# A change to a kernel

A Trainium2 kernel in Tile. Each change is traced through the code before it is run; then its result is given, and at the end why.

## The inputs

From the reference program:

~~~python
D_MODEL = 1024
BATCH = 1
SEQ = 1024
DEPTH = 2
GRID_W = 64
CTX_LEN = 256
N_MIXERS = 2
EPS = 1e-6
D_RNN = 1024
RG_BLOCKS = 8
RG_BLOCK = D_RNN // RG_BLOCKS
CONV_W = 4
CONV_LEFT = 2
RG_C = 8.0
DA_HEADS = 8
DA_HEAD_DIM = D_MODEL // DA_HEADS // 2
ROPE_THETA = 10000.0
Q_BLOCK = 128
N_EXPERTS = 32
N_GROUPS = 4
EXPERTS_PER_GROUP = N_EXPERTS // N_GROUPS
TOP_K = 2
D_EXPERT = 512
MOE_BLOCK = 128
kernel_name = 'hybrid_rglru_diffattn_groupmoe_block'
_drawn_inputs = setup_inputs
def setup_inputs(seed: int = 0) -> dict:
    key = jax.random.key(seed)
    ks = iter(jax.random.split(key, 40))
    f32 = jnp.float32
    nrm = lambda shape, sc: jax.random.normal(next(ks), shape, f32) * sc
    n_rg = (DEPTH + N_MIXERS - 1) // N_MIXERS
    n_da = DEPTH // N_MIXERS
    D = D_MODEL
    a8 = jax.random.uniform(next(ks), (n_rg, 2, D_RNN), f32, 0.9, 0.999)
    p = a8 ** (1.0 / RG_C)
    rg_lambda = jnp.log(p) - jnp.log1p(-p)
    return {
        'x': nrm((BATCH, SEQ, D), 1.0),
        'c': nrm((BATCH, D), 1.0),
        'ctx': nrm((BATCH, CTX_LEN, D), 1.0),
        'c_ctx': nrm((D,), 1.0),
        'w_mod': nrm((DEPTH, D, 6 * D), 0.5 * D ** -0.5),
        'b_mod': nrm((DEPTH, 6 * D), 0.02),
        'norm1_g': 1.0 + nrm((DEPTH, D), 0.05),
        'norm2_g': 1.0 + nrm((DEPTH, D), 0.05),
        'rg_w_in': nrm((n_rg, D, 2 * D_RNN), D ** -0.5),
        'rg_conv_w': nrm((n_rg, CONV_W, D_RNN), CONV_W ** -0.5),
        'rg_conv_b': nrm((n_rg, D_RNN), 0.02),
        'rg_gate_a_w': nrm((n_rg, 2, RG_BLOCKS, RG_BLOCK, RG_BLOCK), RG_BLOCK ** -0.5),
        'rg_gate_a_b': nrm((n_rg, 2, D_RNN), 0.02),
        'rg_gate_x_w': nrm((n_rg, 2, RG_BLOCKS, RG_BLOCK, RG_BLOCK), RG_BLOCK ** -0.5),
        'rg_gate_x_b': nrm((n_rg, 2, D_RNN), 0.02),
        'rg_lambda': rg_lambda,
        'rg_w_out': nrm((n_rg, D_RNN, D), D_RNN ** -0.5),
        'da_w_qkv': nrm((n_da, D, 3 * D), D ** -0.5),
        'da_lambda': nrm((n_da, 4, DA_HEAD_DIM), 0.1),
        'da_subln_g': 1.0 + nrm((n_da, 2 * DA_HEAD_DIM), 0.05),
        'da_w_o': nrm((n_da, D, D), D ** -0.5),
        'router_w': nrm((D, N_EXPERTS), D ** -0.5),
        'router_bias': nrm((N_EXPERTS,), 0.01),
        'moe_w_gate': nrm((DEPTH, N_EXPERTS, D, D_EXPERT), D ** -0.5),
        'moe_w_up': nrm((DEPTH, N_EXPERTS, D, D_EXPERT), D ** -0.5),
        'moe_w_down': nrm((DEPTH, N_EXPERTS, D_EXPERT, D), D_EXPERT ** -0.5),
        'final_g': 1.0 + nrm((D,), 0.05),
    }
def setup_inputs(seed=0):
    import zlib
    import numpy as np
    out = dict(_drawn_inputs(seed))
    spreads = {}
    factors = {'rg_gate_a_b': 6.961, 'rg_gate_x_b': 4.724, 'da_subln_g': 4.146}
    for name, (base, spread) in spreads.items():
        noise = np.random.default_rng([zlib.crc32(name.encode()), seed]).standard_normal(out[name].shape)
        drawn = base * np.exp(spread * noise) if base else spread * noise
        out[name] = __import__('jax').numpy.asarray(drawn.astype(out[name].dtype))
    for name, factor in factors.items():
        out[name] = (out[name] * factor).astype(out[name].dtype)
    return out
~~~

## The kernel

This version passes the check below. Parts that the changes do not touch are left out, as marked.

~~~python
import math
from contextlib import ExitStack
import numpy as np
import concourse.bass as bass
import concourse.tile as tile
from concourse import mybir
from concourse._compat import with_exitstack
from concourse.masks import make_identity
F32 = mybir.dt.float32
F32R = mybir.dt.float32r
I32 = mybir.dt.int32
AF = mybir.ActivationFunctionType
OP = mybir.AluOpType
AX = mybir.AxisListType
PSUM = bass.MemoryType.PSUM
DRAM = bass.MemoryType.DRAM
P = 128
D = 1024
KD = D // P
S = 1024
C = 256
T = S + C
E = 32
F = 512
KF = F // P
NB = 8
UL = 2 + C + 2 + S + 1
UO = UL - 3
XO = C + 2
EPS = 1e-6
BIG = 1.0e30
HEADS = 8
HD = 64
LAMBDA_INIT = 0.8 - 0.6 * math.exp(-0.3)
XT = S // P
TT = T // P
OOB = 1 << 20
def hi_lo(nc, hi, lo, src):
    nc.scalar.copy(hi, src)
    nc.vector.tensor_tensor(lo, src, hi.bitcast(F32), OP.subtract)
def mm3(nc, ps, lh, ll, rh, rl, start, stop):
    nc.tensor.matmul(ps, lh, rh, start=start, stop=False)
    nc.tensor.matmul(ps, ll, rh, start=False, stop=False)
    nc.tensor.matmul(ps, lh, rl, start=False, stop=stop)
@with_exitstack
def model(ctx, tc, A, out, dbg=None, stop=None):
    nc = tc.nc
    dbg = dbg or {}
    ctx.enter_context(tc.manual_schedule())
    def pool(name, bufs=1, side=None, space=None):
        kw = {}
        if space is not None:
            kw["space"] = space
        if side is not None:
            kw["side"] = side
        return tc.alloc_tile_pool(name=name, bufs=bufs, reuse_waits="tile" if space is not DRAM else "pool", **kw)
    dram = pool("dram", space=DRAM)
    modd = [dram.tile([2, 6 * D], F32, name=f"modd{l}") for l in range(2)]
    hsyd = dram.tile([D, T], F32, name="hsyd")
    xd = dram.tile([T, D], F32, name="xd")
    xe = dram.tile([S, D], F32, name="xe")
    od = dram.tile([S, D], F32, name="od")
    h2d = [dram.tile([T, D], F32, name="h2d0"), dram.tile([S, D], F32, name="h2d1")]
    yd = [dram.tile([2 * T, D], F32, name="yd0"), dram.tile([2 * S, D], F32, name="yd1")]
    slotd = [dram.tile([E * T, 3], I32, name="slotd0"), dram.tile([E * S, 3], I32, name="slotd1")]
    const = pool("const")
    ident = const.tile([P, P], F32, name="ident")
    make_identity(nc, ident)
    epst = const.tile([P, 1], F32, name="epst")
    nc.vector.memset(epst, EPS)
    vec = const.tile([P, 120], F32, name="vec")
    cs = const.tile([P, KD, 32], F32, name="cs")
    nc.vector.memset(cs, 0.0)
    crg = const.tile([P, 16], F32, name="crg")
    crn = const.tile([P, 16], F32, name="crn")
    htp = pool("ht", side="right")
    hth = htp.tile([P, KD, T], F32R, name="hth")
    htl = htp.tile([P, KD, T], F32R, name="htl")
    modp = pool("modp")
    rawp = pool("rawp")
    wsp = pool("wsp")
    pb = pool("pb")
    psA = pool("psA", space=PSUM)
    vrow = pb.tile([120, P], F32, name="vrow")
    empty = pb.tile([P, E * T // P, 3], I32, name="empty")
    nc.gpsimd.memset(empty[:, :, 0:2], OOB)
    nc.gpsimd.memset(empty[:, :, 2:3], 0)
    for l, n in ((0, T), (1, S)):
        nc.gpsimd.dma_start(slotd[l].rearrange("(p r) c -> p (r c)", p=P),
                            empty[:, 0:E * n // P, :].rearrange("p r c -> p (r c)"))
    nc.sync.dma_start(vrow[88:96, :], A["c"].rearrange("o (j p) -> (o j) p", p=P))
    nc.sync.dma_start(vrow[96:104, :], A["c_ctx"].rearrange("(j p) -> j p", p=P))
    nc.sync.dma_start(vrow[0:32, :], A["rg_conv_w"][0].rearrange("k (b p) -> (k b) p", p=P))
    nc.sync.dma_start(vrow[32:40, :], A["rg_conv_b"].rearrange("o (b p) -> (o b) p", p=P))
    nc.sync.dma_start(vrow[40:56, :], A["rg_gate_a_b"][0].rearrange("d (b p) -> (d b) p", p=P))
    nc.sync.dma_start(vrow[56:72, :], A["rg_gate_x_b"][0].rearrange("d (b p) -> (d b) p", p=P))
    nc.sync.dma_start(vrow[104:120, :], A["norm1_g"].rearrange("l (j p) -> (l j) p", p=P))
    nc.sync.dma_start(vrow[72:88, :], A["rg_lambda"][0].rearrange("d (b p) -> (d b) p", p=P))
    def mod_load(l, r, j):
        res = []
        for h in range(2):
            wm = modp.tile([P, 1024], F32, name="wm", bufs=4)
            c0 = r * 2048 + h * 1024
            nc.sync.dma_start(wm, A["w_mod"][l].rearrange("(j p) n -> p j n", p=P)[:, j, c0:c0 + 1024])
            res.append(wm)
        return res
    bmod = modp.tile([P, 512], F32, name="bmod")
    nc.vector.memset(bmod, 0.0)
    def mod_bias(l, r):
        for v in range(2):
            for g in range(4):
                nc.sync.dma_start(bmod[32 * g + v:32 * g + v + 1, :],
                                  A["b_mod"][l:l + 1, r * 2048 + g * 512:r * 2048 + (g + 1) * 512])
# ... lines 114 to 124 left out
    def mod_cols(l, mt, ps):
        for cc in range(4):
            nc.tensor.transpose(ps[:, cc * P:(cc + 1) * P], mt[:, cc * P:(cc + 1) * P], ident)
# ... lines 128 to 132 left out
    def mod_steps(l, r, pspool, tag, bufs=1):
        mod_bias(l, r)
        ps = pspool.tile([P, 512], F32, name="mps", tag=tag, bufs=bufs)
# ... lines 136 to 147 left out
    def rsqrt_mean(pl, dst, sums, n, tag="rs", width=D):
# ... lines 149 to 158 left out
    nc.tensor.transpose(vps[:, :120], vrow, ident[:120, :120])
# ... lines 160 to 163 left out
    for _ in mod_steps(0, 0, psA, "mod", 2):
# ... lines 165 to 171 left out
    nc.scalar.activation(t0, t0, AF.Exp, scale=-1.0)
# ... lines 173 to 185 left out
    def src_tok(t):
        return A["ctx"][0, t * P:(t + 1) * P, :] if t < 2 else A["x"][0, (t - 2) * P:(t - 1) * P, :]
    def bcast_mod(dst, l, v, ch, n=D):
        nc.sync.dma_start(dst, modd[l][v, ch * D:ch * D + n].partition_broadcast(P))
    def mod_rows(pl, l, v, ch_shift, ch_scale, gname, tag, gt=None):
        g = pl.tile([P, D], F32, name=f"g{tag}")
        s = pl.tile([P, D], F32, name=f"s{tag}")
        if gt is None:
            gt = pl.tile([P, D], F32, name=f"n{gname}")
            nc.sync.dma_start(gt, A[gname][l].partition_broadcast(P))
# ... lines 196 to 199 left out
    raws = {}
    def w_raw(key, src):
        raw = rawp.tile([P, KD, P], F32, name="raw", bufs=2)
        nc.sync.dma_start(raw, src)
        raws[key] = raw
    ws = {}
    def w_split(key):
        raw = raws.pop(key)
        wh = wsp.tile([P, KD, P], F32R, name="wh", bufs=2)
        wl = wsp.tile([P, KD, P], F32R, name="wl", bufs=2)
        hi_lo(nc, wh, wl, raw)
        ws[key] = (wh, wl)
    win = A["rg_w_in"][0].rearrange("(j p) n -> p j n", p=P)
    def load_u(b):
        w_raw(("u", b), win[:, :, D + b * P:D + (b + 1) * P])
    def load_y(b):
        w_raw(("y", b), win[:, :, b * P:(b + 1) * P])
    def load_g(b):
        gr = pcp.tile([P, 4, P], F32, name="gr", bufs=1)
        nc.sync.dma_start(gr[:, 0:2, :], A["rg_gate_a_w"][0, :, b].rearrange("d k j -> k d j"))
        nc.sync.dma_start(gr[:, 2:4, :], A["rg_gate_x_w"][0, :, b].rearrange("d k j -> k d j"))
        raws[("g", b)] = gr
    def split_g(b):
        gr = raws.pop(("g", b))
# ... lines 224 to 230 left out
    def transpose_tile(dst_ps, src):
        for j in range(KD):
            nc.tensor.transpose(dst_ps[:, j, :], src[:, j * P:(j + 1) * P], ident)
    xn = {}
    ht_ps = {}
    def b_load(t):
        xt = pb.tile([P, D], F32, name="xt", bufs=6)
        nc.sync.dma_start(xt, src_tok(t))
        xn[t] = xt
    def b_norm(t):
        xt = xn[t]
        sq = pb.tile([P, D], F32, name="sq")
# ... lines 243 to 247 left out
    def b_trans(t, pp, tag):
        pt = pp.tile([P, KD, P], F32, name="pt", tag=tag, bufs=2)
        transpose_tile(pt, xn.pop(t))
        ht_ps[t] = pt
    def b_evac(t, l, v):
        pt = ht_ps.pop(t)
        h = pb.tile([P, KD, P], F32, name="hT", bufs=2)
        for j in range(KD):
            nc.scalar.activation(h[:, j, :], pt[:, j, :], AF.Identity, bias=mcol[l][:, v, j:j + 1],
                                 scale=mcol[l][:, v, 8 + j:9 + j])
# ... lines 258 to 262 left out
    def proj_piece(ps, w, piece):
        c0, n = piece
        wh, wl = w
        for j in range(KD):
            mm3(nc, ps[:, :n], wh[:, j, :], wl[:, j, :], hth[:, j, c0:c0 + n], htl[:, j, c0:c0 + n],
# ... lines 268 to 275 left out
    w0 = ws.pop(("u", 0))
# ... lines 277 to 294 left out
    pb.release()
# ... lines 296 to 307 left out
    psA.release()
    psC = pool("psC", space=PSUM)
    fillers = []
    def fill():
        while fillers:
# ... lines 313 to 315 left out
            except StopIteration:
                fillers.pop(0)
    def proj(key, tag, nb, evac):
        w = ws.pop(key)
        for i, pc in enumerate(PIECES):
            ps = psC.tile([P, 512], F32, name="ps_" + tag, tag=tag, bufs=nb)
# ... lines 322 to 335 left out
    def gates(b):
        uc, uh, ul = uts[b]
        gh, gl = ws.pop(("g", b))
        res = []
        for q in range(4):
# ... lines 341 to 343 left out
            for (c0, n) in GP:
                ps = psC.tile([P, 512], F32, name="ps_g", tag="g", bufs=3)
                mm3(nc, ps[:, :n], gh[:, q, :], gl[:, q, :], uh[:, c0:c0 + n], ul[:, c0:c0 + n], True, True)
                nc.scalar.activation(o[:, c0:c0 + n], ps[:, :n], AF.Sigmoid, bias=bias)
            res.append(o)
        return res
    def recur_a(b, gts):
        uc = uts.pop(b)[0]
        ts = []
        for d in range(2):
# ... lines 354 to 358 left out
            nc.scalar.activation(tt_, r, AF.Tanh, scale=crn[:, col])
            nc.scalar.activation(r, r, AF.Exp, scale=crg[:, col])
            nc.scalar.activation(qq, r, AF.Square)
            nc.vector.scalar_tensor_tensor(tt_, qq, 1.0, tt_, op0=OP.add, op1=OP.mult)
            ts.append(tt_)
# ... lines 364 to 382 left out
    def y_block(b):
        y = pcp.tile([P, T], F32, name="y")
# ... lines 385 to 388 left out
        hs = hss.pop(b)
        nc.vector.tensor_tensor(y[:, 0:C], y[:, 0:C], hs[:, 0:C], OP.mult)
        nc.vector.tensor_tensor(y[:, C:T], y[:, C:T], hs[:, XO:UO], OP.mult)
# ... lines 392 to 397 left out
    for rr in [(0, 1), (0, 2), (1, 0), (1, 1), (1, 2)]:
        fillers.append(mod_steps(*rr, psC, "mod"))
# ... lines 400 to 402 left out
            load_g(b + 1)
        if b + 2 < NB:
            load_u(b + 2)
        load_y(b)
        if nxt:
            proj(("u", b + 1), "u", 2, u_evac1)
            split_g(b + 1)
        if b + 2 < NB:
            w_split(("u", b + 2))
        gts = gates(b)
        if nxt:
            u_conv(b + 1)
        ra = recur_a(b, gts)
        if b > 0:
            y_block(b - 1)
        w_split(("y", b))
        hss[b] = recur_b(*ra)
    y_block(NB - 1)
    while fillers:
        fill()
    if "mod" in dbg:
        nc.gpsimd.dma_start(dbg["mod"], modd[0])
    if "hsy" in dbg:
        nc.gpsimd.dma_start(dbg["hsy"], hsyd)
    psC.release()
    pcp.release()
    htp.release()
    if stop == "c":
        for p_ in (wsp, rawp, modp, const, dram):
            p_.release()
        return
    wsp.release()
    rawp.release()
    modp.release()
    con2 = pool("con2")
    ones = con2.tile([P, P], F32, name="ones")
    nc.gpsimd.memset(ones, 1.0)
    upper = con2.tile([P, P], F32, name="upper")
    nc.gpsimd.affine_select(upper, ones, pattern=[[1, P]], compare_op=OP.is_gt, fill=0.0, base=0,
                            channel_multiplier=-1)
    spacer = con2.tile([1, 1], F32, name="spacer")
    ipart = con2.tile([P, 1], I32, name="ipart")
    nc.gpsimd.iota(ipart, pattern=[[0, 1]], base=0, channel_multiplier=1)
    ie_i = con2.tile([P, E], I32, name="ie_i")
    nc.gpsimd.iota(ie_i, pattern=[[1, E]], base=0, channel_multiplier=0)
    ie = con2.tile([P, E], F32, name="ie")
    nc.vector.tensor_scalar(ie, ie_i, 1.0 / 64.0, None, op0=OP.mult)
    rwt = con2.tile([P, KD, E], F32, name="rwt")
    nc.sync.dma_start(rwt, A["router_w"].rearrange("(j p) e -> p j e", p=P))
# ... lines 452 to 457 stand in the diff
        wl = wop.tile([P, KD, D], F32R, name="wol")
        pd = pool("pd")
        ps = pool("psD", space=PSUM)
        variants = sorted(set(v for _, v in order))
        for j in range(KD):
            raw = pd.tile([P, D], F32, name="woraw", bufs=2)
            nc.sync.dma_start(raw, w_src[j * P:(j + 1) * P, :])
            hi_lo(nc, wh[:, j, :], wl[:, j, :], raw)
        gt = pd.tile([P, D], F32, name="n2g")
        nc.sync.dma_start(gt, A["norm2_g"][l].partition_broadcast(P))
        rows = {}
        for v in variants:
            g1 = pd.tile([P, D], F32, name=f"gate{v}")
            bcast_mod(g1, l, v, 2)
            g2, s2, _ = mod_rows(pd, l, v, 3, 4, "norm2_g", f"m{v}", gt)
            rows[v] = (g1, g2, s2)
        macc = pd.tile([P, E], F32, name="macc")
        nc.vector.memset(macc, 0.0)
        st, xt, op_, h2s, lgs, scat, oh = {}, {}, {}, {}, {}, [], {}
        def load(i):
            t, v = order[i]
            xt[i] = pd.tile([P, D], F32, name="xres", bufs=2)
            nc.sync.dma_start(xt[i], x_src(t))
            st[i] = load_st(pd, ps, t)
        def matmuls(i):
            raw = st.pop(i)
            sh = pd.tile([P, KD, P], F32R, name="sth", bufs=2)
            sl = pd.tile([P, KD, P], F32R, name="stl", bufs=2)
            hi_lo(nc, sh, sl, raw)
            o = ps.tile([P, D], F32, name="o", bufs=2)
            for h in range(2):
                c = slice(h * 512, h * 512 + 512)
                for j in range(KD):
                    mm3(nc, o[:, c], sh[:, j, :], sl[:, j, :], wh[:, j, c], wl[:, j, c], j == 0, j == KD - 1)
            op_[i] = o
        def resid(i):
            t, v = order[i]
            g1, g2, s2 = rows[v]
            o, x = op_.pop(i), xt.pop(i)
            x1 = pd.tile([P, D], F32, name="x1", bufs=2)
            nc.vector.tensor_tensor(x1, o, g1, OP.mult)
            nc.vector.tensor_tensor(x1, x1, x, OP.add)
            nc.gpsimd.dma_start(x_dst(t), x1)
            sq = pd.tile([P, D], F32, name="sq2")
            ss = pd.tile([P, 1], F32, name="ss2", bufs=2)
            nc.scalar.activation(sq, x1, AF.Square, accum_out=ss)
            rstd = pd.tile([P, 1], F32, name="rstd2", bufs=2)
            rsqrt_mean(pd, rstd, ss, 1, "r2")
            h2 = pd.tile([P, D], F32, name="h2", bufs=2)
# ... lines 507 to 510 left out
        def router(i):
            h2 = h2s.pop(i)
# ... lines 513 to 517 left out
            for j in range(KD):
                nc.tensor.matmul(lg[:, :E], h2t[:, j, :], rwt[:, j, :], start=(j == 0), stop=(j == KD - 1))
            sc = pd.tile([P, E], F32, name="sc", bufs=2)
            nc.scalar.activation(sc, lg[:, :E], AF.Sigmoid)
            sm = pd.tile([P, E], F32, name="sm", bufs=2)
# ... lines 523 to 535 left out
            o01 = pd.tile([P, 2, E], F32, name="o01", bufs=2)
            tmp = pd.tile([P, E], F32, name="rtmp")
# ... lines 538 to 550 left out
            mt = pd.tile([P, E], F32, name="mtok", bufs=2)
            nc.vector.tensor_tensor(mt, o01[:, 0, :], o01[:, 1, :], OP.add)
            oh[i] = (o01, sel, mt)
        def slots(i):
            t, v = order[i]
            o01, sel, mt = oh.pop(i)
            rk = ps.tile([P, 512], F32, name="rk", bufs=1)
            nc.tensor.matmul(rk[:, :E], upper, mt, start=True, stop=False)
            nc.tensor.matmul(rk[:, :E], ones, macc, start=False, stop=True)
            tmp = pd.tile([P, E], F32, name="rtmp2")
            for k in range(2):
                nc.vector.scalar_tensor_tensor(tmp, o01[:, k, :], 1.0, rk[:, :E], op0=OP.mult, op1=OP.mult,
                                               accum_out=sel[:, 8 + k:9 + k])
            nc.vector.tensor_tensor(macc, macc, mt, OP.add)
            nc.vector.tensor_scalar(sel[:, 10:12], sel[:, 2:4], 64.0, None, op0=OP.mult)
            row = pd.tile([P, 2, 4], I32, name="row", bufs=3)
            nc.vector.scalar_tensor_tensor(row[:, :, 3], sel[:, 8:10], float(E), sel[:, 10:12], op0=OP.mult, op1=OP.add)
            for k in range(2):
                nc.vector.tensor_scalar(row[:, k, 0:1], ipart, t * P, None, op0=OP.add)
                nc.vector.tensor_scalar(row[:, k, 1:2], ipart, k * N + t * P, None, op0=OP.add)
            nc.vector.tensor_copy(row[:, :, 2].bitcast(F32), sel[:, 4:6])
            for k in range(2):
                nc.gpsimd.memset(spacer, 0.0)
                si = nc.gpsimd.indirect_dma_start(
                    out=slotd[l][0:E * N, :], out_offset=bass.IndirectOffsetOnAxis(ap=row[:, k, 3:4], axis=0),
                    in_=row[:, k, 0:3], in_offset=None)
                for o in scat:
                    tc.declare_no_dep(si.ins, o.ins, reason="slots of different tokens")
                scat.append(si)
        n = len(order)
        load(0)
        matmuls(0)
        for i in range(n):
            if i + 1 < n:
                load(i + 1)
                matmuls(i + 1)
            resid(i)
            if i > 0:
                slots(i - 1)
            router(i)
        slots(n - 1)
        ct = ps.tile([P, 512], F32, name="rk", bufs=1)
        nc.tensor.matmul(ct[:, :E], ones, macc, start=True, stop=True)
        nc.vector.tensor_scalar(nblk[l], ct[:, :E], 127.0, None, op0=OP.add)
        nc.vector.tensor_scalar(nblk[l], nblk[l], 7, None, op0=OP.arith_shift_right)
        ps.release()
        pd.release()
        wop.release()
    def st0(pl, ps, t):
        raw = pl.tile([P, KD, P], F32, name="straw", bufs=2)
        c0 = t * P + C if t < XT else (t - XT) * P
        nc.sync.dma_start(raw, hsyd.rearrange("(b p) t -> p b t", p=P)[:, :, c0:c0 + P])
        return raw
    def x_in(t):
        return A["x"][0, t * P:(t + 1) * P, :] if t < XT else A["ctx"][0, (t - XT) * P:(t - XT + 1) * P, :]
    post_mixer(0, T, [(t, 0 if t < XT else 1) for t in range(TT)], st0, A["rg_w_out"][0], x_in,
               lambda t: xd[t * P:(t + 1) * P, :])
    for nm, src in (("x1", xd), ("h2", h2d[0]), ("slots", slotd[0])):
        if nm in dbg and stop == "d":
            nc.gpsimd.dma_start(dbg[nm], src)
    if "nblk" in dbg:
        nc.gpsimd.dma_start(dbg["nblk"], nblk[0])
    if stop == "d":
# ... lines 614 to 624 stand in the diff
            nc.gpsimd.dma_start(tb, slotd[l][j * P * E:(j + 1) * P * E, :].rearrange("(p e) c -> p e c", e=E))
            tabs.append(tb)
# ... lines 627 to 698 stand in the diff
        def cols(tb, e):
            return tb[:, e, 0:1], tb[:, e, 1:2], tb[:, e, 2:3].bitcast(F32)
        def block(e, i, tb, ee):
# ... lines 702 to 737 stand in the diff
                block(e, i, tabs[1], e)
                with tc.If(nb > 2):
                    with tc.For_i(2, nb, 1) as j:
# ... lines 741 to 753 stand in the diff
        for p_ in (con2, const, dram):
            p_.release()
        return
    htp = pool("ht1", side="right")
    hth = htp.tile([P, KD, T], F32R, name="hth")
    htl = htp.tile([P, KD, T], F32R, name="htl")
    pa = pool("pa")
    pw = pool("pw")
    pe_ = pool("pe")
    psE = pool("psE", space=PSUM)
    wqkv = A["da_w_qkv"][0].rearrange("(j p) n -> p j n", p=P)
    qkvw = {}
    qraw = {}
    def qkv_load(h):
        for s_ in range(3):
            for k in range(2):
                raw = pw.tile([P, 4, P], F32, name="qraw", bufs=6)
                c0 = s_ * D + h * P
                nc.sync.dma_start(raw, wqkv[:, k * 4:(k + 1) * 4, c0:c0 + P])
                qraw[(h, s_, k)] = raw
    def qkv_split(h):
        wh = pw.tile([P, KD, 384], F32R, name="qwh", bufs=1)
        wl = pw.tile([P, KD, 384], F32R, name="qwl", bufs=1)
        for s_ in range(3):
            for k in range(2):
                sl = (slice(None), slice(k * 4, k * 4 + 4), slice(s_ * P, s_ * P + P))
                hi_lo(nc, wh[sl], wl[sl], qraw.pop((h, s_, k)))
        qkvw[h] = (wh, wl)
    cost = pa.tile([P, XT, HD], F32, name="cost")
    sint = pa.tile([P, XT, HD], F32, name="sint")
    nc.sync.dma_start(cost, A["rope_cos"].rearrange("(t p) d -> p t d", p=P))
    nc.sync.dma_start(sint, A["rope_sin"].rearrange("(t p) d -> p t d", p=P))
    nlam = pa.tile([P, 1], F32, name="nlam")
    ssq = con2.tile([P, XT, HEADS], F32, name="ssq")
    lv = pe_.tile([P, 4, HD], F32, name="lv")
    nc.sync.dma_start(lv, A["da_lambda"][0].rearrange("a d -> (a d)").partition_broadcast(P))
    lp = pe_.tile([P, 2, HD], F32, name="lp")
    ls = pe_.tile([P, 2], F32, name="ls")
    nc.vector.tensor_tensor(lp, lv[:, 0::2, :], lv[:, 1::2, :], OP.mult)
    nc.vector.tensor_reduce(ls, lp, AX.X, OP.add)
    nc.scalar.activation(ls, ls, AF.Exp)
    nc.vector.tensor_tensor(nlam, ls[:, 1:2], ls[:, 0:1], OP.subtract)
    nc.vector.tensor_scalar(nlam, nlam, -LAMBDA_INIT, None, op0=OP.add)
    KT, KL, KC, V = [], [], [], []
    def kv_tiles(pl, i):
        KT.append(pl.tile([P, 2, T], F32R, name=f"KT{i}"))
        KL.append(pl.tile([P, T], F32R, name=f"KL{i}"))
        KC.append(pl.tile([P, C], F32R, name=f"KC{i}"))
        V.append(pl.tile([P, TT, P], F32, name=f"V{i}"))
# ... lines 803 to 805 left out
    def qkv(h, t, pp, tag, nb):
        wh, wl = qkvw[h]
        c0, n = (0, 384) if t < XT else (P, 256)
        acc = pp.tile([P, 512], F32, name="qkv", tag=tag, bufs=nb)
        tc_ = slice(t * P, (t + 1) * P)
        for j in range(KD):
            mm3(nc, acc[:, :n], hth[:, j, tc_], htl[:, j, tc_], wh[:, j, c0:c0 + n], wl[:, j, c0:c0 + n],
# ... lines 813 to 831 left out
    def qk_t(h, t, pp, tag, nb):
        qk = QK.pop((h, t))
        b = h % 2
        pt = pp.tile([P, 4, P], F32, name="qkt", tag=tag, bufs=nb)
        tc_ = slice(t * P, (t + 1) * P)
        for i in range(0 if t < XT else 2, 4):
            nc.tensor.transpose(pt[:, i, :], qk[:, i, :, :].rearrange("p a d -> p (a d)"), ident)
# ... lines 839 to 852 left out
    for v in range(2):
        g = pe_.tile([P, D], F32, name=f"grow{v}")
        bcast_mod(g, 0, v, 5)
        grow.append(g)
# ... lines 857 to 859 left out
    def combine_load(l, pl, t, N):
        xt = pl.tile([P, D], F32, name="cx", bufs=2)
        y0 = pl.tile([P, D], F32, name="cy0", bufs=2)
        y1 = pl.tile([P, D], F32, name="cy1", bufs=2)
# ... lines 864 to 866 left out
        nc.sync.dma_start(y1, yd[l][N + t * P:N + (t + 1) * P, :])
# ... lines 868 to 885 left out
    def e_trans(t):
        pt = psE.tile([P, KD, P], F32, name="ept", bufs=2)
        xt, xn_, y1 = e_in.pop(t)
# ... lines 889 to 891 left out
    def e_evac(t):
        pt = hps.pop(t)
        v = 0 if t < XT else 1
        h = eh.pop(t).rearrange("p (j t) -> p j t", j=KD)
        for j in range(KD):
            nc.scalar.activation(h[:, j, :], pt[:, j, :], AF.Identity, bias=mcol[1][:, v, j:j + 1],
                                 scale=mcol[1][:, v, 8 + j:9 + j])
# ... lines 899 to 901 left out
    combine_load(0, pe_, 0, T)
    combine_load(0, pe_, 1, T)
    e_front(0)
    for t in range(TT):
        e_trans(t)
        if t + 2 < TT:
            combine_load(0, pe_, t + 2, T)
# ... lines 909 to 918 left out
    psE.release()
    pe_.release()
# ... lines 921 to 925 left out
    p1 = pf.tile([P, T], F32, name="p1")
    p2 = pf.tile([P, T], F32, name="p2")
    wT = pf.tile([P, TT, P], F32, name="wT")
    sc_ = psF.tile([P, 2, T], F32, name="sc")
# ... lines 930 to 932 left out
    def scores(h, i):
        b = h % 2
        qs = QS.pop((h, i))
        def piece(half, k, first):
            c0, n = SP[half][k]
            o = flat[:, half * T + c0:half * T + c0 + n]
            if not first and (half, k) == (0, 2):
                nc.tensor.matmul(o, qs[:, 0, :], KC[b], start=False, stop=True)
            elif first:
                nc.tensor.matmul(o, qs[:, half, :], KT[b][:, half, c0:c0 + n], start=True, stop=False)
            else:
                r = slice(half * HD, (half + 1) * HD)
                nc.tensor.matmul(o, qs[r, half, :], KL[b][r, c0:c0 + n], start=False, stop=True,
                                 tile_position=(half * HD, 0))
        for (half, k, first) in ((0, 0, 1), (0, 1, 1), (0, 2, 1), (0, 2, 0), (1, 0, 1), (1, 1, 1), (1, 2, 1),
                                 (0, 0, 0), (1, 0, 0), (0, 1, 0), (1, 1, 0), (1, 2, 0)):
            piece(half, k, first)
    def softmax(h, i):
        st = pf.tile([P, 8], F32, name="st", bufs=3)
        for half in range(2):
            nc.vector.tensor_reduce(st[:, half:half + 1], sc_[:, half, :], AX.X, OP.max)
            nc.vector.tensor_scalar(st[:, 2 + half:3 + half], st[:, half:half + 1], -0.125, None, op0=OP.mult)
        for half, p in ((0, p1), (1, p2)):
            nc.scalar.activation(p, sc_[:, half, :], AF.Exp, bias=st[:, 2 + half:3 + half], scale=0.125,
                                 accum_out=st[:, 4 + half:5 + half])
        stat[(h, i)] = st
    def weigh(h, i):
        st = stat[(h, i)]
        nc.vector.reciprocal(st[:, 6:8], st[:, 4:6])
        nc.vector.scalar_tensor_tensor(st[:, 0:1], st[:, 4:5], st[:, 7:8], nlam, op0=OP.mult, op1=OP.mult)
        nc.vector.scalar_tensor_tensor(p1, p2, st[:, 0:1], p1, op0=OP.mult, op1=OP.add)
    def w_t():
        for g in range(3):
            n = 4 if g < 2 else 2
            pt = psF.tile([P, 4, P], F32, name="wtp", tag="m", bufs=3)
            for j in range(n):
                k = g * 4 + j
                nc.tensor.transpose(pt[:, j, :], p1[:, k * P:(k + 1) * P], ident)
            nc.scalar.copy(wT[:, g * 4:g * 4 + n, :], pt[:, 0:n, :])
    def p_v(h, i):
        st = stat.pop((h, i))
        po = psF.tile([P, 512], F32, name="po", tag="m", bufs=3)
        for k in range(TT):
            nc.tensor.matmul(po[:, 0:P], wT[:, k, :], V[h % 2][:, k, :], start=(k == 0), stop=(k == TT - 1))
        ot = pf.tile([P, P], F32, name="ot", bufs=2)
        sq = pf.tile([P, P], F32, name="osq", bufs=1)
        nc.scalar.activation(ot, po[:, 0:P], AF.Copy, scale=st[:, 6:7])
        nc.scalar.activation(sq, ot, AF.Square, accum_out=ssq[:, i, h:h + 1])
        nc.gpsimd.dma_start(od[i * P:(i + 1) * P, h * P:(h + 1) * P], ot)
    steps = [(h, i) for h in range(HEADS) for i in range(XT)]
    todo = {0: [0, 1], 1: [2], 2: [3, 8], 3: [4], 4: [5], 5: [6, 9], 6: [7], 7: []}
    prev = None
    pend = []
    for (h, i) in steps:
        if i == 0 and h + 2 < HEADS:
            qkv_load(h + 2)
        scores(h, i)
        if prev is not None:
            w_t()
        softmax(h, i)
        if prev is not None:
            p_v(*prev)
        if h + 1 < HEADS:
            new = todo[i]
            for t in new:
                qkv(h + 1, t, psF, "m", 3)
            while pend:
                qk_t(*pend.pop(0), psF, "m", 3)
            pend += [(h + 1, t) for t in new]
            if i == XT - 1 and h + 2 < HEADS:
                qkv_split(h + 2)
        weigh(h, i)
        prev = (h, i)
    w_t()
    p_v(*prev)
    psF.release()
    pf.release()
    pw.release()
    pa.release()
    htp.release()
    if "o" in dbg:
        nc.gpsimd.dma_start(dbg["o"], od)
    sub = con2.tile([P, P], F32, name="sub")
    nc.sync.dma_start(sub, A["da_subln_g"][0].partition_broadcast(P))
    nc.vector.tensor_scalar(sub, sub, 1.0 - LAMBDA_INIT, None, op0=OP.mult)
    ors = con2.tile([P, XT * HEADS], F32, name="ors")
    rsqrt_mean(con2, ors, ssq.rearrange("p t h -> p (t h)"), XT * HEADS, "ors", P)
    def st1(pl, ps, t):
        raw = pl.tile([P, D], F32, name="oraw", bufs=2)
        nc.sync.dma_start(raw, od[t * P:(t + 1) * P, :])
        for h in range(HEADS):
            c = slice(h * P, (h + 1) * P)
            nc.vector.scalar_tensor_tensor(raw[:, c], raw[:, c], ors[:, t * HEADS + h:t * HEADS + h + 1], sub,
                                           op0=OP.mult, op1=OP.mult)
        pt = ps.tile([P, KD, P], F32, name="pt2", bufs=1)
        transpose_tile(pt, raw)
        return pt
    post_mixer(1, S, [(t, 0) for t in range(XT)], st1, A["da_w_o"][0], lambda t: xe[t * P:(t + 1) * P, :],
               lambda t: xd[t * P:(t + 1) * P, :])
    if "x1" in dbg and stop == "w":
        nc.gpsimd.dma_start(dbg["x1"], xd[0:S, :])
        nc.gpsimd.dma_start(dbg["h2"], h2d[1])
    if stop == "w":
# ... lines 1036 to 1042 stand in the diff
    fg = pz.tile([P, D], F32, name="fg")
    nc.sync.dma_start(fg, A["final_g"].partition_broadcast(P))
    combine_load(1, pz, 0, S)
    combine_load(1, pz, 1, S)
    for t in range(XT):
        if t + 2 < XT:
            combine_load(1, pz, t + 2, S)
        xt = combine(1, t, gz)
        ss = pz.tile([P, 1], F32, name="zss", bufs=2)
        nc.scalar.activation(e_in[t][1], xt, AF.Square, accum_out=ss)
        rstd = pz.tile([P, 1], F32, name="zrstd", bufs=2)
        rsqrt_mean(pz, rstd, ss, 1, "zr")
        ot = pz.tile([P, D], F32, name="zo", bufs=2)
        nc.vector.scalar_tensor_tensor(ot, xt, rstd, fg, op0=OP.mult, op1=OP.mult)
        nc.gpsimd.dma_start(out[0, t * P:(t + 1) * P, :], ot)
    pz.release()
    con2.release()
    const.release()
    dram.release()
def _consts():
    n_freq = HD // 4
    tok = np.arange(S)
    inv = (1.0 / (np.float32(10000.0) ** (np.arange(n_freq, dtype=np.float32) / np.float32(n_freq)))).astype(np.float32)
    pos = np.stack([tok // 64, tok % 64], -1).astype(np.float32)
    ang = pos[:, :, None] * inv
    ang = np.broadcast_to(ang[:, :, None, :], (S, 2, 2, n_freq)).astype(np.float32)
    sign = np.array([-1.0, 1.0], np.float32)[None, None, :, None]
    return {"rope_cos": np.cos(ang).astype(np.float32).reshape(S, HD),
            "rope_sin": (np.sin(ang) * sign).astype(np.float32).reshape(S, HD)}
_INS = ["x", "c", "ctx", "c_ctx", "w_mod", "b_mod", "norm1_g", "norm2_g", "rg_w_in", "rg_conv_w", "rg_conv_b",
        "rg_gate_a_w", "rg_gate_a_b", "rg_gate_x_w", "rg_gate_x_b", "rg_lambda", "rg_w_out", "da_w_qkv", "da_lambda",
        "da_subln_g", "da_w_o", "router_w", "router_bias", "moe_w_gate", "moe_w_up", "moe_w_down", "final_g"]
def kernel(**inputs):
    import concourse.bacc as _bacc
    from concourse.bass_utils import run_bass_kernel_spmd as _run
    nc = _bacc.Bacc("TRN2", target_bir_lowering=False, num_devices=1)
    arrays, aps = {}, {}
    data = {n: np.ascontiguousarray(inputs[n]) for n in _INS}
    data.update(_consts())
    for n, a in data.items():
        arrays[f"in_{n}_dram"] = a
        aps[n] = nc.dram_tensor(f"in_{n}_dram", a.shape, mybir.dt.from_np(a.dtype), kind="ExternalInput").ap()
    out = nc.dram_tensor("out_0_dram", (1, S, D), F32, kind="ExternalOutput").ap()
    with tile.TileContext(nc) as tc:
        model(tc, aps, out)
    r = _run(nc, [arrays], core_ids=[0])
    return r.results[0]["out_0_dram"]
~~~

## The check

Each version is built for the chip and then run in the instruction-level simulator with its race detector on. The run must end, and the outputs must be finite and agree with the reference within bounds. A version can fail by a data race, a semaphore race, a deadlock, NaN or inf, wrong values, a read of memory that it has not written, or a refusal by the build. The simulator fills memory that was never written with NaN and refuses most reads of bytes that still belong to an earlier tile. Tile gives a tile its slot at its first write; tiles of one tag take their slots in the order in which the code first writes them, while other ready work may be reordered; a deadlock over slots is found when the kernel is built.

## Change 1, to the kernel above

~~~diff
--- before.py
+++ after.py
@@ -452,6 +452,15 @@
     rbt = con2.tile([P, E], F32, name="rbt")
     nc.sync.dma_start(rbt, A["router_bias"].partition_broadcast(P))
     nblk = [con2.tile([P, E], I32, name=f"nblk{l}") for l in range(2)]
+    def w_chunk(l, mraw, e, c):
+        raw = mraw.tile([P, 4, F], F32, name="graw", bufs=5)
+        w = A["moe_w_gate" if c % 2 == 0 else "moe_w_up"][l]
+        r0 = (c // 2) * 512
+        nc.sync.dma_start(raw, w[e, r0:r0 + 512, :].rearrange("(p j) f -> p j f", p=P))
+        return raw
+    def w_first(l):
+        mraw = pool("mraw")
+        return mraw, {(0, c): w_chunk(l, mraw, 0, c) for c in range(4)}
     def post_mixer(l, N, order, load_st, w_src, x_src, x_dst, prep=None):
         wop = pool("wop", side="right")
         wh = wop.tile([P, KD, D], F32R, name="woh")
@@ -614,11 +623,11 @@
         for p_ in (con2, const, dram):
             p_.release()
         return
-    def moe(l, N):
+    def moe(l, N, mraw, first):
         gup = pool("gup", side="right")
         pm = pool("pm")
         ps = pool("psM", space=PSUM)
-        wg, wu, wd = A["moe_w_gate"][l], A["moe_w_up"][l], A["moe_w_down"][l]
+        wd = A["moe_w_down"][l]
         tabs = []
         for j in range(2):
             tb = pm.tile([P, E, 3], I32, name=f"tab{j}")
@@ -627,72 +636,72 @@
         xbs = [pm.tile([P, D], F32, name=f"xb{i}") for i in range(2)]
         for xb in xbs:
             nc.gpsimd.memset(xb, 0.0)
-        chunks = {}
-        raws = {}
-        def ch_load(e, c):
-            raw = pm.tile([P, 4, F], F32, name="graw", bufs=3)
-            w = wg if c % 2 == 0 else wu
-            r0 = (c // 2) * 512
-            nc.sync.dma_start(raw, w[e, r0:r0 + 512, :].rearrange("(j p) f -> p j f", p=P))
-            raws[(e, c)] = raw
-        def ch_split(e, c):
+        chunks, raws, downs = {}, dict(first), {}
+        def load(e, c):
+            if e >= E:
+                return
+            if c < 4:
+                raws[(e, c)] = w_chunk(l, mraw, e, c)
+            else:
+                wt = pm.tile([P, 2, D], F32, name="wd", bufs=3)
+                nc.sync.dma_start(wt, wd[e].rearrange("(p j) n -> p j n", p=P)[:, (c - 4) * 2:(c - 4) * 2 + 2, :])
+                downs[(e, c - 4)] = wt
+        def split(e, c):
+            if e >= E:
+                return
             raw = raws.pop((e, c))
             h = gup.tile([P, 4, F], F32R, name="gh", bufs=6)
             lo = gup.tile([P, 4, F], F32R, name="gl", bufs=6)
             hi_lo(nc, h, lo, raw)
             chunks[(e, c)] = (h, lo)
-        downs = {}
-        def d_load(e):
-            res = []
-            for h in range(2):
-                wt = pm.tile([P, KF, 512], F32, name="wd", bufs=3)
-                nc.sync.dma_start(wt, wd[e, :, h * 512:(h + 1) * 512].rearrange("(j p) n -> p j n", p=P))
-                res.append(wt)
-            downs[e] = res
         xhl = [(pm.tile([P, KD, P], F32R, name=f"xh{i}"), pm.tile([P, KD, P], F32R, name=f"xl{i}")) for i in range(2)]
         sg = pm.tile([P, F], F32, name="sg")
-        hm = pm.tile([P, F], F32, name="hm")
-        htt = [pm.tile([P, KF, P], F32, name=f"hts{i}") for i in range(2)]
+        hms = [pm.tile([P, F], F32, name=f"hm{i}") for i in range(2)]
+        htt = pm.tile([P, KF, P], F32, name="hts")
         yms = [pm.tile([P, D], F32, name=f"ym{i}") for i in range(2)]
         tabj = pm.tile([P, 1, 3], I32, name="tabj")
         p_x = ps.tile([P, KD, P], F32, name="p_x")
         p_g = ps.tile([P, F], F32, name="p_g")
         p_u = ps.tile([P, F], F32, name="p_u")
         p_h = ps.tile([P, KF, P], F32, name="p_h")
-        p_y = [ps.tile([P, 512], F32, name=f"p_y{i}") for i in range(2)]
+        p_y = ps.tile([P, 2, 512], F32, name="p_y")
         scat = []
         def gather(i, idx):
             nc.gpsimd.indirect_dma_start(out=xbs[i], out_offset=None, in_=h2d[l][0:N, :],
                                          in_offset=bass.IndirectOffsetOnAxis(ap=idx, axis=0),
                                          bounds_check=N - 1, oob_is_err=False)
         def x_t(i):
-            transpose_tile(p_x, xbs[i])
+            xv = xbs[i].rearrange("t (h p j) -> t h j p", h=2, j=4)
+            for k in range(KD):
+                nc.tensor.transpose(p_x[:, k, :], xv[:, k // 4, k % 4, :], ident)
             hi_lo(nc, xhl[i][0], xhl[i][1], p_x)
-        def gate_up(e, i):
+        def gate_up(e, i, c):
             xh, xl = xhl[i]
-            for c in range(4):
-                ch, cl = chunks[(e, c)]
-                for j in range(4):
-                    k = (c // 2) * 4 + j
-                    mm3(nc, p_g if c % 2 == 0 else p_u, xh[:, k, :], xl[:, k, :], ch[:, j, :], cl[:, j, :],
-                        k == 0, k == KD - 1)
-        def act():
+            ch, cl = chunks[(e, c)]
+            for j in range(4):
+                k = (c // 2) * 4 + j
+                mm3(nc, p_g if c % 2 == 0 else p_u, xh[:, k, :], xl[:, k, :], ch[:, j, :], cl[:, j, :],
+                    k == 0, k == KD - 1)
+        def silu():
             nc.scalar.activation(sg, p_g, AF.Silu)
-            nc.vector.tensor_tensor(hm, sg, p_u, OP.mult)
+        def mult(i):
+            nc.vector.tensor_tensor(hms[i], sg, p_u, OP.mult)
         def h_t(i):
+            hv = hms[i].rearrange("t (p j) -> t j p", j=KF)
             for j in range(KF):
-                nc.tensor.transpose(p_h[:, j, :], hm[:, j * P:(j + 1) * P], ident)
-            nc.vector.tensor_copy(htt[i], p_h)
-        def down(e, i, wcol, idx):
-            y = yms[i]
-            for h in range(2):
-                for j in range(KF):
-                    nc.tensor.matmul(p_y[h], htt[i][:, j, :], downs[e][h][:, j, :], start=(j == 0), stop=(j == KF - 1))
-                nc.scalar.activation(y[:, h * 512:(h + 1) * 512], p_y[h], AF.Copy, scale=wcol)
+                nc.tensor.transpose(p_h[:, j, :], hv[:, j, :], ident)
+            nc.vector.tensor_copy(htt, p_h)
+        def down(e, c):
+            for j in range(2):
+                for h in range(2):
+                    nc.tensor.matmul(p_y[:, h, :], htt[:, 2 * c + j, :], downs[(e, c)][:, j, h * 512:(h + 1) * 512],
+                                     start=(c == 0 and j == 0), stop=(c == 1 and j == 1))
+        def y_out(i, wcol, idx):
+            nc.scalar.activation(yms[i], p_y.rearrange("p h n -> p (h n)"), AF.Copy, scale=wcol)
             nc.gpsimd.memset(spacer, 0.0)
             si = nc.gpsimd.indirect_dma_start(out=yd[l][0:2 * N, :],
                                               out_offset=bass.IndirectOffsetOnAxis(ap=idx, axis=0),
-                                              in_=y, in_offset=None, bounds_check=2 * N - 1, oob_is_err=False)
+                                              in_=yms[i], in_offset=None, bounds_check=2 * N - 1, oob_is_err=False)
             for o in scat:
                 tc.declare_no_dep(si.ins, o.ins, reason="rows of different slots")
             scat.append(si)
@@ -702,36 +711,51 @@
             gi, si, wc = cols(tb, ee)
             gather(i, gi)
             x_t(i)
-            gate_up(e, i)
-            act()
-            h_t(i)
-            down(e, i, wc, si)
-        for c in range(2):
-            ch_load(0, c)
-            ch_split(0, c)
+            for c in range(4):
+                gate_up(e, i, c)
+            silu()
+            mult(1 - i)
+            h_t(1 - i)
+            for c in range(2):
+                down(e, c)
+            y_out(1 - i, wc, si)
+        def tail(e):
+            i = e % 2
+            _, si, wc = cols(tabs[0], e)
+            return [lambda: h_t(i), lambda: down(e, 0), lambda: (down(e, 1), y_out(i, wc, si))]
         gather(0, cols(tabs[0], 0)[0])
+        gather(1, cols(tabs[0], 1)[0])
+        split(0, 0)
+        load(1, 0)
+        split(0, 1)
+        load(1, 1)
+        load(0, 4)
+        load(0, 5)
         x_t(0)
+        old = [lambda: None] * 3
         for e in range(E):
             i = e % 2
-            gi, si, wc = cols(tabs[0], e)
-            for c in (2, 3):
-                ch_load(e, c)
-            d_load(e)
-            if e + 1 < E:
-                gather(1 - i, cols(tabs[0], e + 1)[0])
-                for c in (0, 1):
-                    ch_load(e + 1, c)
-            for c in (2, 3):
-                ch_split(e, c)
-            gate_up(e, i)
+            split(e, 2)
+            load(e + 1, 2)
+            gate_up(e, i, 0)
+            old[0]()
+            split(e, 3)
+            load(e + 1, 3)
+            gate_up(e, i, 1)
+            old[1]()
+            split(e + 1, 0)
+            load(e + 2, 0)
+            load(e + 1, 4)
+            gate_up(e, i, 2)
+            silu()
+            old[2]()
             if e + 1 < E:
                 x_t(1 - i)
-                ch_split(e + 1, 0)
-            act()
-            h_t(i)
-            if e + 1 < E:
-                ch_split(e + 1, 1)
-            down(e, i, wc, si)
+            split(e + 1, 1)
+            load(e + 2, 1)
+            load(e + 1, 5)
+            gate_up(e, i, 3)
+            mult(i)
             nb = nc.values_load(nblk[l][0:1, e:e + 1], min_val=0, max_val=N // P,
                                 skip_runtime_bounds_check_because="an expert has at most N tokens")
             with tc.If(nb > 1):
@@ -741,13 +765,16 @@
                         nc.gpsimd.dma_start(tabj[:, 0, :], slotd[l].rearrange("(j p e) c -> j p e c", e=E, p=P)[
                             bass.ds(j, 1), :, e, :].rearrange("o p c -> (o p) c"))
                         block(e, i, tabj, 0)
-            for c in range(4):
-                chunks.pop((e, c))
-            downs.pop(e)
+            if e + 2 < E:
+                gather(i, cols(tabs[0], e + 2)[0])
+            old = tail(e)
+        for step in old:
+            step()
         ps.release()
         pm.release()
         gup.release()
-    moe(0, T)
+        mraw.release()
+    moe(0, T, *w_first(0))
     if "y" in dbg:
         nc.gpsimd.dma_start(dbg["y"], yd[0])
     if stop == "m":
@@ -1036,7 +1063,7 @@
         for p_ in (con2, const, dram):
             p_.release()
         return
-    moe(1, S)
+    moe(1, S, *w_first(1))
     pz = pool("pz")
     gz = pz.tile([P, D], F32, name="gz")
     bcast_mod(gz, 1, 0, 5)
~~~

### Trace

1. Hunks in diff order.
- H1: `w_chunk` loads tag `graw` (`bufs=5`, new pool `mraw`) with `(p j) f`. `w_first` preloads (0,0..3).
- H2: `moe` takes `mraw, first`.
- H3: `load` and `split`. `wd` becomes [P,2,D] with `(p j) n`, `bufs=3`. New `hms[2]`, a single `htt`, `p_y` as [P,2,512]. Strided transposes in `x_t` and `h_t`. `down` is split by `c`, and `y_out` reads all of `p_y`.
- H4: `block` uses `hms[1-i]` and `yms[1-i]`. `tail(e)` is deferred into trip e+1, and the load/split order is new.
- H5: `gather(i, e+2)` moves after the If. The last tail runs after the loop, then `mraw.release()`.
- H6: layer 1 calls `w_first(1)`.

2. Do the layouts contract matching rows? Chunk c holds row `r0 + p*4 + j`, with `r0 = (c//2)*512`. `xv[t,h,j,p]` is column `h*512 + p*4 + j`, and `k` selects `h = k//4`, `j = k%4`. `gate_up` uses `k = (c//2)*4 + j`, so the rows match. For down, `wt[p,j']` is row `p*4 + 2(c-4) + j'`. `htt[p, 2c+j, t]` is `hm[t, p*4+2c+j]`, the same row. The transpose inputs step 4 elements inside a partition, and dim 0 stays the partition.

3. PSUM. `p_x` takes 2 banks, `p_g`, `p_u` and `p_h` take 1 each, and `p_y` takes 2, for a total of 7 of 8. Each `p_y[:, h, :]` is one bank, and each gets `start` at `c == 0 and j == 0`, so the two interleaved groups clear only their own bank. `y_out` reads 1024 fp32 from PSUM; the passing `softmax` activation already reads 1280, and the Trainium skill, "ScalarE: Activation LUTs", gives 4K as the PSUM free-dimension limit.

4. SBUF, per partition. Before: `graw` 3×8 KiB, `wd` 3×8, `hm` 2, `htt` 4. After: `graw` 40, `wd` 24, `hms` 4, `htt` 2, which is 16 KiB more.
- `gup`: 12×8 = 96 KiB.
- `pm`: `xbs` 8, `xhl` 16, `sg` 2, `hms` 4, `htt` 2, `yms` 8, `wd` 24, tables about 1, for about 65 KiB.
- With `mraw`: 96 + 65 + 40 = 201 KiB.
- `const`: `ident` 512, `vec` 480, `cs` 1024, `crg`/`crn` 128 and `epst`, about 2.2 KB. `mcol` is defined in lines left out.
- `con2`: `ones` 512, `upper` 512, `rwt` 1024, `ie_i`/`ie` 256, `rbt` 128, `nblk` 256. In layer 1 it adds `ssq` 256, `sub` 512, `ors` 256, for about 3.8 KB.

In bytes: 98304 + 40960 + 65536 + 780 + 2200 + 3800 ≈ 211,600, against about 212,992 (208 KiB, from the Trainium skill, "SBUF — State Buffer"). The printed tiles fit with roughly 1.4 KB to spare. Padding and unseen tiles are not counted, so space stays an open risk.

5. `graw` slots, 5. The preload takes 4. `split(0,0)` leaves 3, `load(1,0)` makes 4, `split(0,1)` leaves 3, and `load(1,1)` makes 4. In every trip a split precedes each gate/up load, so the count peaks at 4, plus one slot of slack. No raw is read inside the If.

6. `gh`/`gl` slots, 6 each. All four chunks of e are read again by `block(e, ...)` inside `tc.If(nb > 1)`. Before If(0) the written chunks are (0,0), (0,1), (0,2), (0,3), (1,0), (1,1), which is exactly 6. In trip 1, `split(1,2)`, `split(1,3)`, `split(2,0)` and `split(2,1)` take the slots of (0,0..3), whose last reader is If(0), already past. The count holds at 6 on every trip but the last.

7. `wd` slots, 3. Name the tiles D(e,c). Write order: D(0,0) and D(0,1) in the prologue, then in trip 0 `load(e + 1, 4)` gives D(1,0) and `load(e + 1, 5)` gives D(1,1). The readers of D(0,0) are `down(0,0)` inside If(0), through `block`, and `old[1]()` of trip 1, since `old = tail(e)` is set only after the If. D(0,1) is read in If(0) and in `old[2]()` of trip 1. So D(1,1) is the fourth tile of the tag, written in trip 0 while all three slots are live. It needs the slot of D(0,0), which is released only after `down(0,0)` in trip 1.

8. Can that load simply wait until trip 1? Its DMA is on `nc.sync`, traced before If(0). A Tile `If` is scheduled as a unit, and outside work is not interleaved with it. The release it needs lies both inside If(0) and after it. Follow the chain forward for a deferred case. `down(0,0)` of trip 1 follows `split(1,2)`, `gate_up(1,1,0)`, `h_t(0)`, `split(1,3)` and `gate_up(1,1,1)`. Those need raws (1,2) and (1,3), loaded before D(1,1), so they do not depend on it by data. The dependence is through order: the kernel runs under `tc.manual_schedule()`, and the load stands ahead of `nc.values_load` and If(0) in the traced order. If the sync engine takes part in the branch, it reaches the If only after issuing D(1,1), which waits on matmuls in and after that If. That is a cycle. The Trainium skill does not say which engines enter an If.

9. Compare with the passing code. There `d_load(e)` writes 2 tiles per trip, both finally read by `down(e)` and If(e) of the same trip. No load ever waited on a release that lay beyond an If. The new code breaks this on the first trip.

10. Count a middle trip. At `load(e+1,4)` in trip e, D(e-1,0) is freed by `old[1]`, but D(e-1,1) is live until `old[2]`, with D(e,0) and D(e,1) also live. That load would wait only for `old[2]` of the same trip. `load(e+1,5)` then finds D(e,0), D(e,1) and D(e+1,0) live, and D(e,0) is not released before trip e+1. Four live tiles are needed at every If(e) for e < 31; three slots exist. The shortage is structural, not a matter of timing.

11. Remaining places.
- `block` writes `hms[1-i]`, whose deferred reader `h_t` of e-1 ran in `old[0]`; `hms[i]` survives for `tail(e)`.
- `htt` and `p_y` are reused by `block` only after `old[2]` finishes e-1.
- `xhl[i]` and `xbs[i]` are overwritten in `block` after `gate_up(e,i,3)`, and `xhl[1-i]` keeps e+1.
- `gather(i, e+2)` comes after the If, before `x_t` of trip e+1.
- `silu()` follows c=2, the end of the `p_g` group, and `mult(i)` follows c=3.
- `mraw` is released last, in reverse order of allocation on its side.

These lines close their suspicions.

12. Weighing. The layouts and PSUM use are sound. The SBUF sum fits narrowly on printed lines, so a space refusal is possible but unproven. The `wd` shortage appears at trip 0 and at every later trip but the last: a fourth tile is written before an If whose body and aftermath still read the other three. The forecast is a slot deadlock found at build.

Verdict before the run: it deadlocks (chance of passing: 14 in 100).

### Result

The version deadlocked.

~~~text
DeadlockException: Deadlock detected!
Tile wd_5047 (needed by I-5048, InstDMACopy from kernel.py::647) is waiting for a slot of tag 'wd' (without tag= or offset=, a tile's tag is its name) of pool 'pm' (bufs=3); all of that tag's slots are held by wd_4960, wd_4962, wd_5016.
If the tiles on a line above must be live at the same time, raise bufs= for their tag or give some of them another tag.
  line 1113, in kernel: with tile.TileContext(nc) as tc:
~~~

## Trying a fix

Steps 7 and 10 found this fault. `wd_5047`, needed by `I-5048`, is D(1,1); the holders `wd_4960`, `wd_4962` and `wd_5016` are D(0,0), D(0,1) and D(1,0). Four tiles must live across If(0), so `wd` needs a fourth slot. Step 5's unused fifth `graw` slot can pay its 8 KiB.

~~~diff
--- before.py
+++ after.py
@@ -454,5 +454,5 @@
     nblk = [con2.tile([P, E], I32, name=f"nblk{l}") for l in range(2)]
     def w_chunk(l, mraw, e, c):
-        raw = mraw.tile([P, 4, F], F32, name="graw", bufs=5)
+        raw = mraw.tile([P, 4, F], F32, name="graw", bufs=4)
         w = A["moe_w_gate" if c % 2 == 0 else "moe_w_up"][l]
         r0 = (c // 2) * 512
@@ -644,5 +644,5 @@
                 raws[(e, c)] = w_chunk(l, mraw, e, c)
             else:
-                wt = pm.tile([P, 2, D], F32, name="wd", bufs=3)
+                wt = pm.tile([P, 2, D], F32, name="wd", bufs=4)
                 nc.sync.dma_start(wt, wd[e].rearrange("(p j) n -> p j n", p=P)[:, (c - 4) * 2:(c - 4) * 2 + 2, :])
                 downs[(e, c - 4)] = wt
~~~

With four `wd` slots, D(e+1,0) follows `old[1]()` and D(e+1,1) follows `old[2]()`, so each takes a slot whose last read is already traced. Every `graw` load follows a split, so four slots suffice there. The `gh` and `gl` count stays at six. The SBUF total equals the failing version's, about 1 KiB below the limit in layer 1 on printed lines. That narrow space and a fault hidden behind the deadlock are the remaining risks. Chance of passing: 84 in 100.

The patched version passed the check.

The check accepts four `wd` slots and four `graw` slots in both layers; the patched version was not run on a chip. The patch cures the fault for the check and keeps the prefetch, giving up the spare `graw` slot. The two edits were tested only together. "Every `graw` load follows a split" is false: the four loads in `w_first` precede every split and fill four empty slots. Later loads do follow one. Nor does each `wd` load take a slot that was read before: in trip 0, D(1,0) and D(1,1) fill the two slots that the prologue left empty. From trip 1 on the sentence about last reads holds.

## Why change 1 failed

A tile waits while all slots of its tag are held; the message states that rule. Here D(1,1) is written before If(0) in the traced order, under `tc.manual_schedule()`, while the earliest release of any of the three held slots needs the `down(0,0)` of trip 1, behind that `If`. The build found no order in which the write gets a slot. The original kernel also had `bufs=3`, but `d_load(e)` wrote two tiles per trip, and their last readers lay in the same trip.

On a chip. The build stops while the instructions are being ordered, so no program exists and nothing reaches a chip.

The trace in hindsight. Step 7 decided it: four `wd` tiles against three slots in trip 0, and step 10 showed the same on later trips.

Step 8 rested on a guess, "If the sync engine takes part in the branch"; the message reports the slot wait and does not settle which engines enter an If. Step 4 left out `mcol` and other unprinted tiles. The patched version trades one 8 KiB slot for another, so the pass shows that the space suffices, though not the exact sum. The pass also supports the layout check of step 2, the peak of four in step 5 and the slot count of step 6, since the patch leaves those layouts and the order of loads and splits as they were.

To carry over. When a change defers a tile's last reader into the next trip or prefetches further ahead, count the live tiles of that tag at each new write against `bufs`, including readers inside a later `tc.If`. Where the last reader of the slot that a load must take lies behind a `tc.If` that itself comes behind the load, as here, give the tag that many slots, for example paid for from a tag with slack, or move the load, for example after that reader.
